# A change to a kernel

A Trainium2 kernel in Tile for eight cores. Each change is traced through the code before it is run; then its result is given, and at the end why.

## The inputs

From the reference program:

~~~python
D_MODEL = 1024
BATCH = 1
SEQ = 1024
DEPTH = 1
MIX_WIDTH = D_MODEL
CONV_CH = MIX_WIDTH // 2
CONV_GROUPS = 8
CONV_WIDTH = 31
RWKV_HEAD = 64
RWKV_CH = MIX_WIDTH - CONV_CH
RWKV_HEADS = RWKV_CH // RWKV_HEAD
LORA_W = 32
LORA_A = 32
LORA_V = 32
LORA_G = 96
RWKV_IN = 3 * RWKV_CH + LORA_W + LORA_A + LORA_G
IN_COLS = 2 * CONV_CH + RWKV_IN
N_GROUPS = 4
EXPERTS_PER_GROUP = 8
N_EXPERTS = N_GROUPS * EXPERTS_PER_GROUP
TOP_K = 2
EXPERT_FF = 512
MOE_BLOCK = 512
PLE_DIM = 256
NORM_EPS = 1e-6
LN_EPS = 1e-5
GN_EPS = 64e-5
kernel_name = "hymba_conformer_rwkv7_hmoe"
~~~

The reference program's inputs, by name, type and shape, before any split over the cores:

~~~text
x: bfloat16 [1, 1024, 1024]
p: bfloat16 [1, 1, 1024, 256]
mix_norm: bfloat16 [1, 1024]
w_in: bfloat16 [1, 1024, 2720]
conv_w: bfloat16 [1, 31, 512]
conv_b: bfloat16 [1, 512]
conv_ln_g: bfloat16 [1, 512]
conv_ln_b: bfloat16 [1, 512]
rwkv_mu: bfloat16 [1, 1696]
rwkv_w0: bfloat16 [1, 512]
rwkv_w2: bfloat16 [1, 32, 512]
rwkv_a0: bfloat16 [1, 512]
rwkv_a2: bfloat16 [1, 32, 512]
rwkv_g2: bfloat16 [1, 96, 512]
rwkv_kk: bfloat16 [1, 512]
rwkv_ka: bfloat16 [1, 512]
rwkv_rk: bfloat16 [1, 8, 64]
rwkv_gn_g: bfloat16 [1, 512]
rwkv_gn_b: bfloat16 [1, 512]
rwkv_v0: bfloat16 [0, 512]
rwkv_v1: bfloat16 [0, 512, 32]
rwkv_v2: bfloat16 [0, 32, 512]
w_out: bfloat16 [1, 1024, 1024]
ffn_norm: bfloat16 [1, 1024]
router_group_w: bfloat16 [1, 1024, 4]
router_group_b: bfloat16 [1, 4]
router_expert_w: bfloat16 [1, 4, 1024, 8]
router_expert_b: bfloat16 [1, 4, 8]
expert_w_gate: bfloat16 [1, 32, 1024, 512]
expert_w_up: bfloat16 [1, 32, 1024, 512]
expert_w_down: bfloat16 [1, 32, 512, 1024]
ple_norm: bfloat16 [1, 1024]
ple_gate_w: bfloat16 [1, 1024, 1024]
ple_proj_w: bfloat16 [1, 256, 1024]
final_norm: bfloat16 [1024]
~~~

## The kernel

This version passes the check below. Parts that the changes do not touch are left out, as marked.

~~~python
import math
import ml_dtypes
import numpy as np
import concourse.bass as bass
from concourse import mybir
from concourse.libnrt import PhysicalAddress, get_dma_mask_from_physical, logical_to_physical_core_id
from concourse.kernels.custom_comms.mesh import tile_mesh_allgather_device, tile_mesh_alltoall_device
F32 = mybir.dt.float32
BF = mybir.dt.bfloat16
I32 = mybir.dt.int32
U32 = mybir.dt.uint32
A = mybir.AluOpType
F = mybir.ActivationFunctionType
RG = [list(range(8))]
CORE = ("core_a", "core_b", "hbm")
DEBUG = ""
CDEC = math.exp(-0.5)
BIG = 1.5 * 2.0 ** 29
def input_shard_spec():
    return {
        "expert_w_gate": (None, CORE, None, None),
        "expert_w_up": (None, CORE, None, None),
        "expert_w_down": (None, CORE, None, None),
    }
# ... lines 25 to 29 left out
    def add(name, arr):
        nonlocal n
        off[name] = (n, n + arr.shape[1])
        n += arr.shape[1]
        cols.append(arr.astype(np.float32))
# ... lines 35 to 52 left out
def kernel(tc, ins, outs):
    nc = tc.nc
    V, S, G, T = nc.vector, nc.scalar, nc.gpsimd, nc.tensor
    pid = nc.partition_id()
    cnp, coff, selnp = _consts()
    NCST = cnp.shape[1]
# ... lines 59 to 63 left out
    with es:
        per = es.enter_context(tc.sbuf_pool(name="per", bufs=1))
        pp = es.enter_context(tc.psum_pool(name="pp", bufs=8))
        dp = es.enter_context(tc.tile_pool(name="dr", bufs=1, space=bass.MemoryType.DRAM))
        def ps(dt=F32):
            return pp.tile([128, 512 if dt == F32 else 1024], dt, name="ps", tag="ps")
        cb = per.tile([128, NCST], BF, name="cb")
        cf = per.tile([128, coff["ones"][1]], F32, name="cf")
        sel = per.tile([24, 8, 128], BF, name="sel")
        def C(name, rows=slice(None), f32=True):
            a, b = coff[name]
            return (cf if f32 else cb)[rows, a:b]
        epsc = per.tile([128, 4], F32, name="epsc")
        V.memset(epsc[:, 0:1], -0.5)
        def rsq(out, in_, n, mul, eps, shape):
            t = per.tile(shape, F32, name="rsq_t", tag="rsq_t")
            V.tensor_scalar(out=t[:], in0=in_, scalar1=mul, scalar2=eps, op0=A.mult, op1=A.add)
            e = epsc[0:shape[0], 0:1]
            if shape[1] > 1:
                e = e.broadcast_to(shape)
            G.tensor_tensor(out=out, in0=t[:], in1=e, op=A.pow)
        cvn = per.tile([128, 8, 64], F32, name="cvn")
        rwn = per.tile([128, 8, 64], F32, name="rwn")
        wp = es.enter_context(tc.sbuf_pool(name="wp", bufs=1))
        weg = wp.tile([128, 4, 8, 512], BF, name="weg")
        weu = [wp.tile([128, 4, 4, 512], BF, name="weu0"), None]
        wo = wp.tile([128, 8, 1024], BF, name="wo")
        xo = wp.tile([128, 1024], BF, name="xo")
        lnb = wp.tile([128, 2, 512], BF, name="lnb")
        hres = wp.tile([128, 1024], F32, name="hres")
        zt = wp.tile([128, 512], BF, name="zt")
        G.memset(zt[:], 0.0)
        pd = [dp.tile([1152, 512], BF, name=f"pd{n}") for n in range(2)]
        td = dp.tile([1024, 1024], BF, name="td")
# ... lines 98 to 104 left out
        xs = pa1.tile([128, 8, 1024], BF, name="xs")
        xv = ins["x"][0].rearrange("(j p) d -> p j d", p=128)
        gcol = pa.tile([128, 8], BF, name="gcol")
        wv = ins["w_in"][0].rearrange("(k p) c -> p k c", p=128)
        wraw = pa1.tile([128, 8, 480], BF, name="wraw")
        D_ = sync.dma_start
        def ldx(*js):
            for j in js:
                D_(out=xs[:, j, :], in_=xv[:, j, :])
        def ldw(t):
            D_(out=wraw[:, :, 64 * t:64 * t + 64], in_=wv[:, :, bass.ds(pid * 64 + t * 512, 64)])
# ... lines 116 to 128 left out
        prow = pa1.tile([16, 128], BF, name="prow")
# ... lines 130 to 138 left out
        V.tensor_copy(out=prow[0:9, 64:128], in_=prow[0:9, 0:64])
        w2a2 = pa.tile([64, 64], BF, name="w2a2")
        D_(out=w2a2[0:32, :], in_=ins["rwkv_w2"][0][:, bass.ds(pid * 64, 64)])
        D_(out=w2a2[32:64, :], in_=ins["rwkv_a2"][0][:, bass.ds(pid * 64, 64)])
        g2 = pa.tile([96, 64], BF, name="g2")
# ... lines 144 to 146 left out
        cwr = pa.tile([32, 64], BF, name="cwr")
        V.memset(cwr[:], 0.0)
        D_(out=cwr[0:31, :], in_=ins["conv_w"][0][:, bass.ds(pid * 64, 64)])
        gnb = pa.tile([128, 2, 64], BF, name="gnb")
        for i, nm in enumerate(("rwkv_gn_g", "rwkv_gn_b")):
            D_(out=gnb[:, i, :], in_=ins[nm][:, bass.ds(pid * 64, 64)].broadcast_to([128, 64]))
        G.tensor_copy(out=cf[:], in_=cb[:, 0:coff["ones"][1]])
        gf = pa.tile([128, 8], F32, name="gf")
        V.tensor_copy(out=gf[:], in_=gcol[:])
        whi = pax.tile([128, 8, 480], BF, name="whi")
        wlo = pax.tile([128, 8, 480], BF, name="wlo")
        def wprep(c0, c1, act):
            for k in range(8):
                if act:
                    S.activation(out=whi[:, k, c0:c1], in_=wraw[:, k, c0:c1], func=F.Copy, scale=gf[:, k:k + 1])
                else:
                    V.tensor_scalar(out=whi[:, k, c0:c1], in0=wraw[:, k, c0:c1], scalar1=gf[:, k:k + 1], scalar2=None, op0=A.mult)
                V.scalar_tensor_tensor(out=wlo[:, k, c0:c1], in0=wraw[:, k, c0:c1], scalar=gf[:, k:k + 1],
                                       in1=whi[:, k, c0:c1], op0=A.mult, op1=A.subtract)
        wprep(320, 480, False)
        xT = pax.tile([128, 8, 1025], BF, name="xT")
        V.memset(xT[:, :, 0:1], 0.0)
        ss = pa.tile([128, 8], F32, name="ss")
        junk = pa1.tile([128, 1024], BF, name="junk")
        idb = C("id", f32=False)
# ... lines 172 to 179 left out
        rstd = pa.tile([128, 8], F32, name="rstd")
        rsq(rstd[:], ss[:], 8, 1.0 / 1024, 1e-6, [128, 8])
        def rows24(src, pool, nm):
            r3 = pool.tile([128, 3, 8], BF, name=nm + "3")
            d = pool.tile([128, 8], F32, name=nm + "d")
            V.tensor_copy(out=r3[:, 0, :], in_=src)
            V.tensor_tensor(out=d[:], in0=src, in1=r3[:, 0, :], op=A.subtract)
            V.tensor_copy(out=r3[:, 1, :], in_=d[:])
            V.tensor_tensor(out=r3[:, 2, :], in0=d[:], in1=r3[:, 1, :], op=A.subtract)
            tp = ps(BF)
            T.transpose(tp[0:24, 0:128], r3[:].rearrange("p a b -> p (a b)"), idb)
            rT = pool.tile([24, 128], BF, name=nm + "T")
            V.tensor_copy(out=rT[:], in_=tp[0:24, 0:128])
            return rT
        rT = rows24(rstd[:], pa, "rs")
        rb = pax.tile([128, 1025], F32, name="rb")
# ... lines 196 to 201 left out
        rf = pax.tile([128, 8, 64], F32, name="rf")
# ... lines 203 to 209 left out
        pc = pa.tile([128, 16], F32, name="pc")
        V.tensor_copy(out=pc[:], in_=tp[:, 0:16])
        ph = pa.tile([128, 8], F32, name="ph")
        V.tensor_scalar(out=ph[:, 0:2], in0=pc[:, 3:5], scalar1=0.5, scalar2=None, op0=A.mult)
        V.tensor_scalar(out=ph[:, 2:3], in0=pc[:, 6:7], scalar1=0.5, scalar2=None, op0=A.mult)
        V.tensor_scalar(out=ph[:, 3:4], in0=pc[:, 6:7], scalar1=-0.5, scalar2=1.0, op0=A.mult, op1=A.add)
# ... lines 216 to 223 left out
        lz = pax.tile([96, 2, 129], F32, name="lz")
        V.memset(lz[:], 0.0)
        V.tensor_tensor(out=lz[:, 0, :], in0=lops[0:96, 0:129], in1=rb[0:96, bass.ds(pid * 128, 129)], op=A.mult)
        V.tensor_tensor(out=lz[0:64, 1, :], in0=lops[0:64, 129:258], in1=rb[0:64, bass.ds(pid * 128, 129)], op=A.mult)
        lzs = pax.tile([96, 2, 128], F32, name="lzs")
        V.tensor_tensor(out=lzs[:], in0=lz[:, :, 0:128], in1=lz[:, :, 1:129], op=A.subtract)
# ... lines 230 to 232 left out
        V.tensor_scalar(out=lzs[:, 0, :], in0=lzs[:, 0, :], scalar1=0.5, scalar2=0.5, op0=A.mult, op1=A.add)
        S.activation(out=lzs[0:32, 1, :], in_=lzs[0:32, 1, :], func=F.Tanh)
        lsend = pa.tile([96, 2, 2, 128], BF, name="lsend")
        V.tensor_copy(out=lsend[:, :, 0, :], in_=lzs[:])
        V.tensor_tensor(out=lsend[:, :, 1, :], in0=lzs[:], in1=lsend[:, :, 0, :], op=A.subtract)
        lall = pa.tile([96, 8, 512], BF, name="lall")
        tile_mesh_allgather_device(tc, lall[:], lsend[:].rearrange("p a b t -> p (a b t)"), "R p f -> S p R f", replica_groups=RG)
        def after(d, dep):
            tc.add_manual_dep(d.ins, dep.ins.name, mybir.DependencyInfo(mybir.DependencyClass.Sync, mybir.DependencyReason.DATA),
                              reason="keep bulk work behind the exchanges")
        def gated(dst, src, dep):
            after(D_(out=dst, in_=src), dep)
        dep = G.tensor_scalar(out=zt[0:1, 0:1], in0=lall[0:1, 0, 0:1], scalar1=0.0, scalar2=None, op0=A.mult)
# ... lines 246 to 251 left out
        rw = wp.tile([128, 8, 36], BF, name="rw")
        rwf = wp.tile([128, 8, 36], F32, name="rwf")
        rbias = wp.tile([128, 36], BF, name="rbias")
        fgc = wp.tile([128, 8], BF, name="fgc")
        fgf = wp.tile([128, 8], F32, name="fgf")
        gnrm = wp.tile([128, 3, 1024], BF, name="gnrm")
# ... lines 258 to 265 left out
        G.tensor_copy(out=fgf[:], in_=fgc[:])
        G.tensor_tensor(out=rwf[:], in0=rw[:], in1=fgf[:].rearrange("p (k o) -> p k o", o=1).broadcast_to([128, 8, 36]), op=A.mult)
# ... lines 268 to 278 left out
        cwc = pcv.tile([128, 32], F32, name="cwc")
        V.memset(cwc[:], 0.0)
        V.tensor_scalar(out=cwc[0:64, 0:31], in0=tp[0:64, 0:31], scalar1=0.5, scalar2=None, op0=A.mult)
        V.tensor_copy(out=cwc[64:128, 1:31], in_=cwc[0:64, 0:30])
        dg = pcv.tile([128, 16, 64], BF, name="dg")
        for s in range(16):
            G.tensor_scalar(out=dg[:, s, :], in0=C("i64", f32=False), scalar1=cwc[:, 30 - 2 * s:31 - 2 * s], scalar2=None, op0=A.mult)
        def proj_unfold(c0, hh):
            o = ps()
            for k in range(8):
                for m, w in enumerate((whi, wlo)):
                    T.matmul(o[:], lhsT=w[:, k, c0:c0 + 128], rhs=xT[:, k, 1 + 512 * hh:513 + 512 * hh],
                             start=(k == 0 and m == 0), stop=(k == 7 and m == 1))
            return o
        def proj_fold(c0):
            o = ps()
            for k in range(8):
                for m, w in enumerate((whi, wlo)):
                    for h in range(2):
                        mv = xT[:, k, 1:1025].rearrange("p (i h q) -> p i h q", i=8, h=2)[:, :, h, :]
                        T.matmul(o[64 * h:64 * h + 64, :], lhsT=w[:, k, c0:c0 + 64], rhs=mv,
                                 start=(k == 0 and m == 0), stop=(k == 7 and m == 1), skip_group_check=True)
            return o
        pa1x.close()
        pr = poolx.enter_context(tc.sbuf_pool(name="pr", bufs=1, side="right", reuse_waits="tile"))
        rmask = pr.tile([128, 8, 64], BF, name="rmask")
        G.memset(rmask[:], 1.0)
        G.memset(rmask[:, :, 0:1], 0.0)
        D = pr.tile([128, 8, 65], F32, name="D")
        G.memset(D[:, :, 0:1], 1.0)
        zsh = [None] * 3
        kk2 = pr.tile([128, 8, 64], F32, name="kk2", tag="tmp", bufs=2)
        for t in (1, 0, 2):
            o = proj_fold(128 + 64 * t)
            zz = pr.tile([128, 8, 65], F32, name="zz", bufs=2)
# ... lines 314 to 317 left out
            zt_ = pr.tile([128, 8, 64], F32, name=f"zs{t}")
# ... lines 319 to 324 left out
        HS = [slice(0, 64), slice(64, 128)]
# ... lines 326 to 329 left out
        kn = pr.tile([128, 8], F32, name="kn")
        V.tensor_scalar(out=kn[:], in0=o[:, 0:8], scalar1=1e-24, scalar2=None, op0=A.max)
        kr = pr.tile([128, 8], F32, name="kr")
        G.tensor_tensor(out=kr[:], in0=kn[:], in1=epsc[:, 0:1].broadcast_to([128, 8]), op=A.pow)
# ... lines 334 to 338 left out
        kkn = pr.tile([128, 8, 64], F32, name="kkn")
        V.scalar_tensor_tensor(out=kkn[:], in0=zk[:], scalar=pc[:, 5:6], in1=kb[:].rearrange("p (i q) -> p i q", i=8), op0=A.mult, op1=A.mult)
        def lora2(row0, wt):
            o = ps()
            for m in range(2):
                for h in range(2):
                    mv = lall[row0:row0 + 32, :, 256 + 128 * m + 64 * h:320 + 128 * m + 64 * h]
                    T.matmul(o[64 * h:64 * h + 64, :], lhsT=wt[row0:row0 + 32, :], rhs=mv, start=m == 0, stop=m == 1, skip_group_check=True)
            return o
        sw = pr.tile([128, 8, 64], F32, name="sw", tag="tmp", bufs=2)
        o = lora2(0, w2a2)
        S.activation(out=sw[:], in_=o[:].rearrange("p (i q) -> p i q", i=8), func=F.Tanh, bias=ph[:, 0:1], scale=0.5)
        tha = pr.tile([128, 8, 64], F32, name="tha")
        o = lora2(32, w2a2)
        S.activation(out=tha[:], in_=o[:].rearrange("p (i q) -> p i q", i=8), func=F.Tanh, bias=ph[:, 1:2], scale=0.5)
        uhi = pcv.tile([128, 32 + 1024], BF, name="uhi")
        ulo = pcv.tile([128, 32 + 1024], BF, name="ulo")
        for u in (uhi, ulo):
            V.memset(u[:, 0:33], 0.0)
        for hh in range(2):
            o = proj_unfold(0, hh)
            zv = pcv.tile([64, 512], F32, name="zv")
            zg = pcv.tile([64, 512], F32, name="zg")
# ... lines 362 to 373 left out
        V.tensor_scalar(out=sw[:], in0=sw[:], scalar1=1.0, scalar2=None, op0=A.add)
        cum = pr.tile([128, 8, 65], F32, name="cum", tag="zz", bufs=2)
        Ei = pr.tile([128, 8, 64], F32, name="Ei")
        AR = pr.tile([128, 8, 128], F32, name="AR")
        BK = pr.tile([128, 8, 128], F32, name="BK")
        t1 = pr.tile([128, 8, 64], F32, name="t1", tag="tmp", bufs=2)
        S.activation(out=t1[:], in_=tha[:], func=F.Identity, scale=ph[:, 2:3], bias=ph[:, 3:4])
        V.tensor_tensor(out=zk[:], in0=zk[:], in1=t1[:], op=A.mult)
        G.tensor_scalar(out=tha[:], in0=tha[:], scalar1=0.5, scalar2=0.5, op0=A.mult, op1=A.add)
        NG = 2
        W = 8 // NG
        GS = [slice(W * g, W * g + W) for g in range(NG)]
# ... lines 386 to 396 left out
        G.tensor_tensor(out=zr[:], in0=zr[:], in1=zk[:], op=A.mult)
        paxx.close()
        pl = poolx.enter_context(tc.sbuf_pool(name="pl", bufs=1, reuse_waits="tile"))
        SC = pl.tile([128, 8, 320], F32, name="SC")
        NA = pr.tile([128, 8, 320], F32, name="NA")
        def scores(i):
            o = ps()
            for hs in HS:
                T.matmul(o[hs, 0:128], lhsT=BK[hs, i, 0:64], rhs=AR[hs, i, :], start=True, stop=True, skip_group_check=True)
                T.matmul(o[hs, 128:256], lhsT=BK[hs, i, 64:128], rhs=AR[hs, i, :], start=True, stop=True, skip_group_check=True)
                T.matmul(o[hs, 256:320], lhsT=AR[hs, i, 0:64], rhs=BK[hs, i, 0:64], start=True, stop=True, skip_group_check=True)
            V.tensor_tensor(out=SC[:, i, :], in0=o[:, 0:320], in1=C("mask"), op=A.mult)
        def natural(i):
            o = ps()
            for hs in HS:
                for c, src in enumerate((BK[hs, i, 0:64], BK[hs, i, 64:128], zvv[hs, i, :], AR[hs, i, 0:64])):
                    T.matmul(o[hs, 64 * c:64 * c + 64], lhsT=src, rhs=C("i64", hs), start=True, stop=True, skip_group_check=True)
            S.copy(out=NA[:, i, 0:256], in_=o[:, 0:256])
        PW = [128, W, 64]
        TTf = pl.tile([128, 8, 64], F32, name="TTf")
        def bc(name):
            a, b = coff[name]
            return cf[:, a:b].rearrange("p (o c) -> p o c", o=1).broadcast_to(PW)
        def mm(pairs):
            o = ps()
            for (L, R, c) in pairs:
                for i in range(W):
                    for hs in HS:
                        T.matmul(o[hs, c * W * 64 + 64 * i:c * W * 64 + 64 * i + 64], lhsT=L(i, hs), rhs=R(i, hs), start=True, stop=True, skip_group_check=True)
            return o
        def at(t):
            return lambda i, hs: t[hs, i, :]
        def half(o, c):
            return o[:, c * W * 64:(c + 1) * W * 64].rearrange("p (i c) -> p i c", i=W)
        def inverse(g):
            gs = GS[g]
            def tl(nm, b=2):
                return pl.tile(PW, F32, name=nm, tag=nm + str(g), bufs=b)
            L, LT = tl("L"), tl("LT")
# ... lines 436 to 441 left out
            for nm in ("o32", "o64"):
                OT = tl("OT")
# ... lines 444 to 459 left out
            for lev in range(2):
                o = mm([(at(OTs[lev]), at(Tm), 0)])
                X = tl("X", 1)
# ... lines 463 to 474 left out
        WU = pl.tile([128, 8, 128], F32, name="WU")
        GT, DH, QT, St = BK[:, :, 64:128], BK[:, :, 0:64], AR[:, :, 0:64], tha
        V.memset(St[0:64, 0, :], 0.0)
        def lakv(g):
            o = ps()
            for i in range(W):
                for hs in HS:
                    T.matmul(o[hs, 64 * i:64 * i + 64], lhsT=SC[hs, W * g + i, 128:192], rhs=NA[hs, W * g + i, 128:192], start=True, stop=True, skip_group_check=True)
            S.copy(out=NA[:, GS[g], 256:320], in_=half(o, 0))
# ... lines 484 to 511 left out
        def scan(i):
            for h, hs in enumerate(HS):
                if i == 7 and h == 1:
                    break
                o = ps()
                T.matmul(o[hs, 0:64], lhsT=GT[hs, i, :], rhs=St[hs, i, :], start=True, stop=True, skip_group_check=True)
                nh, ni = (1, i) if h == 0 else (0, i + 1)
                V.scalar_tensor_tensor(out=St[HS[nh], ni, :], in0=o[hs, 0:64], scalar=D[hs, i, 64:65], in1=DH[hs, i, :], op0=A.mult, op1=A.add)
        def output(i):
# ... lines 521 to 525 left out
            st6 = pl.tile([128, 6], F32, name="st6", bufs=2)
            mv = pl.tile([128, 2], F32, name="mv", bufs=2)
            V.bn_stats(out=st6[:], in_=o[:, 0:64])
            V.bn_aggr(out=mv[:], in_=st6[:])
            rs_ = pl.tile([128, 1], F32, name="rs_", bufs=2)
            rsq(rs_[:], mv[:, 1:2], 1, 1.0, 64e-5, [128, 1])
            y = pl.tile([128, 64], F32, name="y", bufs=2)
            V.scalar_tensor_tensor(out=y[:], in0=o[:, 0:64], scalar=mv[:, 0:1], in1=GG[:, i, :], op0=A.subtract, op1=A.mult)
            V.scalar_tensor_tensor(out=rwn[:, i, :], in0=y[:], scalar=rs_[:], in1=BG[:, i, :], op0=A.mult, op1=A.add)
        def conv_taps():
# ... lines 536 to 542 left out
            cvT = pcv.tile([128, 512], F32, name="cvT")
# ... lines 544 to 552 left out
        def fill(n):
            for _ in range(n):
                next(taps, None)
# ... lines 556 to 566 left out
        live = list(gens)
        while live:
# ... lines 569 to 573 left out
            if not nat_done[0]:
# ... lines 575 to 583 left out
                bon = pl.tile([128, 8], F32, name="bon")
                V.tensor_copy(out=bon[:], in_=o[:, 0:8])
                gt = pr.tile([128, 8, 65], F32, name="gt", tag="zz", bufs=2)
# ... lines 587 to 592 left out
                GG = zk
                BG = Ei
# ... lines 595 to 601 left out
        def step(g, n):
            for _ in range(n):
                next(trs[g], None)
# ... lines 605 to 607 left out
        cr = wp.tile([128, 8, 64], F32, name="cr")
        tile_mesh_alltoall_device(tc, cr[:], cvn[:], replica_groups=RG)
        mTh = wp.tile([128, 4, 128], BF, name="mTh")
        mTl = wp.tile([128, 4, 128], BF, name="mTl")
        cst6 = wp.tile([128, 6], F32, name="cst6")
        cmv = wp.tile([128, 2], F32, name="cmv")
        crs = wp.tile([128, 1], F32, name="crs")
        crf = cr[:].rearrange("p r c -> p (r c)")
        V.bn_stats(out=cst6[:], in_=crf)
        V.bn_aggr(out=cmv[:], in_=cst6[:])
        rsq(crs[:], cmv[:, 1:2], 1, 1.0, 1e-5, [128, 1])
        V.tensor_scalar(out=crf, in0=crf, scalar1=cmv[:, 0:1], scalar2=crs[:], op0=A.subtract, op1=A.mult)
        G.tensor_tensor(out=crf, in0=crf, in1=lnb[:, 0, :], op=A.mult)
        G.tensor_tensor(out=crf, in0=crf, in1=lnb[:, 1, :], op=A.add)
        cth = wp.tile([128, 512], F32, name="cth")
        S.activation(out=cth[:], in_=crf, func=F.Tanh, scale=0.5)
        V.scalar_tensor_tensor(out=crf, in0=cth[:], scalar=1.0, in1=crf, op0=A.add, op1=A.mult)
# ... lines 625 to 657 left out
        if DEBUG == "mix":
            ov = outs[0][0].rearrange("(a p) d -> p a d", p=128)
            dh = per.tile([128, 2, 8, 128], BF, name="dh")
# ... lines 661 to 666 left out
        pb = es.enter_context(tc.sbuf_pool(name="pb", bufs=1, reuse_waits="tile"))
        px1x = contextlib.ExitStack()
        pb1 = px1x.enter_context(tc.sbuf_pool(name="pb1", bufs=1, side="right", reuse_waits="tile"))
        mixr = pb1.tile([128, 8, 64], F32, name="mixr")
# ... lines 671 to 673 left out
        weu[1] = pb.tile([128, 4, 4, 512], BF, name="weu1")
        wed = [pb.tile([128, 4, 4, 512], BF, name=f"wed{n}") for n in range(2)]
        wpg = pb.tile([128, 8, 1024], BF, name="wpg")
        wpp = pb.tile([128, 2, 1024], BF, name="wpp")
        po = pb.tile([128, 256], BF, name="po")
        dep = mixout(mrf, 1.0, 4, hres)
# ... lines 680 to 683 left out
        jk = pb.tile([128, 1024], BF, name="jk")
        s1 = pb.tile([128, 1], F32, name="s1")
        S.activation(out=jk[:], in_=hres[:], func=F.Square, accum_out=s1[:])
        r1 = pb.tile([128, 1], F32, name="r1")
        rsq(r1[:], s1[:], 1, 1.0 / 1024, 1e-6, [128, 1])
        hT = pb1.tile([128, 8, 128], F32, name="hT")
# ... lines 690 to 697 left out
        lg = pb.tile([128, 36], F32, name="lg")
        V.scalar_tensor_tensor(out=lg[:], in0=o[:, 0:36], scalar=r1[:], in1=rbias[:], op0=A.mult, op1=A.add)
        sm = pb.tile([128, 16], F32, name="sm")
        V.reduce_max(out=sm[:, 0:1], in_=lg[:, 0:4], axis=mybir.AxisListType.X)
        V.tensor_scalar(out=sm[:, 1:2], in0=sm[:, 0:1], scalar1=-1.0, scalar2=None, op0=A.mult)
        pen = pb.tile([128, 4], F32, name="pen")
        V.tensor_scalar(out=pen[:], in0=lg[:, 0:4], scalar1=sm[:, 0:1], scalar2=-1e30, op0=A.is_lt, op1=A.mult)
        elm = pb.tile([128, 4, 8], F32, name="elm")
        V.tensor_tensor(out=elm[:], in0=lg[:, 4:36].rearrange("p (g e) -> p g e", g=4), in1=pen[:].rearrange("p (g o) -> p g o", o=1).broadcast_to([128, 4, 8]), op=A.add)
        elf = elm[:].rearrange("p g e -> p (g e)")
        t8 = pb.tile([128, 8], F32, name="t8")
        V.max(out=t8[:], in_=elf)
        ge = pb.tile([128, 4], F32, name="ge")
        S.activation(out=ge[:], in_=lg[:, 0:4], func=F.Exp, bias=sm[:, 1:2], accum_out=sm[:, 2:3])
        V.tensor_tensor(out=sm[:, 3:4], in0=t8[:, 1:2], in1=t8[:, 0:1], op=A.subtract)
        S.activation(out=sm[:, 4:5], in_=sm[:, 3:4], func=F.Exp)
        V.scalar_tensor_tensor(out=sm[:, 5:6], in0=sm[:, 4:5], scalar=1.0, in1=sm[:, 2:3], op0=A.add, op1=A.mult)
        V.reciprocal(out=sm[:, 6:7], in_=sm[:, 5:6])
        V.tensor_tensor(out=sm[:, 7:8], in0=sm[:, 6:7], in1=sm[:, 4:5], op=A.mult)
        gm = pb.tile([128, 2, 32], F32, name="gm")
        V.tensor_scalar(out=gm[:, 0, :], in0=elf, scalar1=t8[:, 0:1], scalar2=sm[:, 6:7], op0=A.is_equal, op1=A.mult)
        V.tensor_scalar(out=gm[:, 1, :], in0=elf, scalar1=t8[:, 1:2], scalar2=sm[:, 7:8], op0=A.is_equal, op1=A.mult)
        gts = pb.tile([128, 8, 4], F32, name="gts")
        V.tensor_tensor(out=gts[:].rearrange("p s e -> p (s e)"), in0=gm[:, 0, :], in1=gm[:, 1, :], op=A.add)
        gr = pb.tile([128, 8, 4], F32, name="gr")
# ... lines 723 to 725 left out
        io64 = wo[:, 0, :].rearrange("p (s a) -> p s a", a=16)
        G.tensor_scalar(out=io64, in0=C("iota", f32=False)[:, 0:64].rearrange("p (s o) -> p s o", o=1).broadcast_to([128, 64, 16]),
                        scalar1=-1.0, scalar2=-1.0, op0=A.mult, op1=A.add)
        tb = pb.tile([128, 1024], BF, name="tb")
        V.scalar_tensor_tensor(out=tb[:], in0=hres[:], scalar=r1[:], in1=gnrm[:, 0, :], op0=A.mult, op1=A.mult)
        def keep_warm(n, dep):
            o = ps()
            for i in range(n):
                after(T.matmul(o[:], lhsT=idb, rhs=wo[:, 6 + i % 2, 0:512], start=True, stop=True, skip_group_check=True), dep)
        mkz = pb.tile([128, 4, 9], BF, name="mkz")
        G.memset(mkz[:, :, 0:1], 0.0)
        rm9 = pb.tile([128, 4, 9], F32, name="rm9")
        G.memset(rm9[:], 1.0)
        G.memset(rm9[:, :, 0:1], 0.0)
        one5 = pb.tile([128, 5], F32, name="one5")
        G.memset(one5[:], 1.0)
        xx5 = pb.tile([128, 5], F32, name="xx5")
        G.memset(xx5[:, 0:1], 0.0)
        os64 = pb.tile([128, 128], BF, name="os64")
        G.memset(os64[:], 1.0 / 64)
        val = pb.tile([128, 2, 2, 16], BF, name="val")
        G.tensor_copy(out=val[:, 0, 0, :], in_=C("pcol", f32=False).broadcast_to([128, 16]))
        G.tensor_copy(out=val[:, 0, 1, :].rearrange("p (a j) -> p a j", a=2), in_=C("jcol", f32=False).rearrange("p (a j) -> p a j", a=1).broadcast_to([128, 2, 8]))
        e64 = pb.tile([128, 4], F32, name="e64")
        G.tensor_scalar(out=e64[:], in0=C("iota", f32=False)[:, 0:4], scalar1=-64.0, scalar2=192.0, op0=A.mult, op1=A.add)
        e1r = pb.tile([1, 4, 8], BF, name="e1r")
        G.tensor_scalar(out=e1r[:], in0=C("iota", f32=False)[0:1, 0:4].rearrange("p (e o) -> p e o", o=1).broadcast_to([1, 4, 8]), scalar1=64.0, scalar2=1.0, op0=A.mult, op1=A.add)
        blk = pb.tile([128, 8], F32, name="blk")
        G.tensor_scalar(out=blk[:], in0=C("e8", f32=False), scalar1=64.0, scalar2=BIG, op0=A.mult, op1=A.add)
        p1024 = pb.tile([128, 2], F32, name="p1024")
        G.tensor_scalar(out=p1024[:, 0:1], in0=C("pcol", f32=False), scalar1=1024.0, scalar2=None, op0=A.add)
        G.tensor_scalar(out=p1024[:, 1:2], in0=C("pcol", f32=False), scalar1=-3072.0, scalar2=None, op0=A.add)
        with tc.collective(replica_groups=RG, shared_outs=[gr[:], td[:]], sems=2) as cc:
            i0 = cc.remote_dma_broadcast_einops(gr[:], gts[:], remote_sem=cc.sems[0], rearrange="R p S f -> S p R f")
            i1 = cc.remote_dma_broadcast_einops(td[:], tb[:], remote_sem=cc.sems[1], repeat="R p f -> S (R p) f")
            cc.wait_inc(cc.sems[0], 16, acquire=[gr[:]])
            cc.wait_inc(cc.sems[1], 16, acquire=[td[:]])
        keep_warm(11, rmm)
        grv = gr[:].rearrange("p j e -> p e j")
        mk = mkz[:, :, 1:9]
        msk = V.tensor_scalar(out=mk, in0=grv, scalar1=0.0, scalar2=None, op0=A.is_gt)
        gated(wed[0][:, 3, :, :], wd[0, 3].rearrange("(k p) d -> p k d", p=128)[:, :, 0:512], msk)
        inc = pb.tile([128, 4, 9], BF, name="inc")
        V.tensor_tensor_scan(out=inc[:].rearrange("p e j -> p (e j)"), data0=rm9[:].rearrange("p e j -> p (e j)"),
                             data1=mkz[:].rearrange("p e j -> p (e j)"), initial=0.0, op0=A.mult, op1=A.add)
# ... lines 771 to 775 left out
        T.matmul(o[:, 64:68], lhsT=os64[:], rhs=inc[:, :, 8], start=True, stop=True, skip_group_check=True)
        keep_warm(8, msk)
        V.tensor_scalar(out=xx5[:, 1:5], in0=o[:, 64:68], scalar1=1.0, scalar2=-65.0 / 128, op0=A.max, op1=A.add)
        V.tensor_scalar(out=xx5[:, 1:5], in0=xx5[:, 1:5], scalar1=12582912.0, scalar2=-12582912.0, op0=A.add, op1=A.add)
        ic = pb.tile([128, 5], F32, name="ic")
        V.tensor_tensor_scan(out=ic[:], data0=one5[:], data1=xx5[:], initial=0.0, op0=A.mult, op1=A.add)
        pad = pb.tile([128, 4], F32, name="pad")
        V.scalar_tensor_tensor(out=pad[:], in0=ic[:, 0:4], scalar=64.0, in1=e64[:], op0=A.mult, op1=A.add)
        sp = pb.tile([128, 4, 8], F32, name="sp")
        V.scalar_tensor_tensor(out=sp[:], in0=o[:, 0:32].rearrange("p (e j) -> p e j", e=4), scalar=64.0,
                               in1=pad[:].rearrange("p (e o) -> p e o", o=1).broadcast_to([128, 4, 8]), op0=A.is_ge, op1=A.mult)
        V.tensor_tensor(out=sp[:], in0=sp[:], in1=o[:, 32:64].rearrange("p (e j) -> p e j", e=4), op=A.add)
        V.tensor_tensor(out=sp[:], in0=sp[:], in1=mk, op=A.mult)
        sab = pb.tile([128, 2, 8], F32, name="sab")
        sabf = sab[:].rearrange("p a j -> p (a j)")
        spj = sp[:].rearrange("p e j -> p j e")
        lob = pb.tile([128, 16], BF, name="lob")
        hif = pb.tile([128, 16], F32, name="hif")
        L = wo[:, 1, :].rearrange("p (s a) -> p s a", a=16)
        def low(a0, a1):
            V.tensor_scalar(out=hif[:, a0:a1], in0=sabf[:, a0:a1], scalar1=-32.5, scalar2=BIG, op0=A.add, op1=A.add)
            V.scalar_tensor_tensor(out=lob[:, a0:a1], in0=hif[:, a0:a1], scalar=BIG, in1=sabf[:, a0:a1], op0=A.subtract, op1=A.subtract)
            V.tensor_tensor(out=L[:, :, a0:a1], in0=io64[:, :, a0:a1], in1=lob[:, a0:a1].rearrange("p (o a) -> p o a", o=1).broadcast_to([128, 64, a1 - a0]), op=A.is_equal)
        V.reduce_max(out=sab[:, 0, :], in_=spj, axis=mybir.AxisListType.X)
        V.reduce_sum(out=sab[:, 1, :], in_=spj, axis=mybir.AxisListType.X)
        V.tensor_tensor(out=sab[:, 1, :], in0=sab[:, 1, :], in1=sab[:, 0, :], op=A.subtract)
        low(0, 8)
        low(8, 16)
        last = [None]
        def tables(blocks, nh, nb, pool, tg):
            nq = nh * nb
            H = pool.tile([128, 16, nq], BF, name="H" + tg)
            V.tensor_tensor(out=H[:], in0=hif[:].rearrange("p (a o) -> p a o", o=1).broadcast_to([128, 16, nq]),
                            in1=blocks.rearrange("p (o q) -> p o q", o=1).broadcast_to([128, 16, nq]), op=A.is_equal)
            HV = pool.tile([128, 2, 16, nq, 2], BF, name="HV" + tg)
            def sums(v):
                for c in range(2):
                    last[0] = V.tensor_tensor(out=HV[:, v, :, :, c], in0=H[:], in1=val[:, v, c, :].rearrange("p (a o) -> p a o", o=1).broadcast_to([128, 16, nq]), op=A.mult)
                o = ps()
                for a in range(16):
                    for h in range(nh):
                        T.matmul(o[64 * h:64 * h + 64, 0:2 * nb], lhsT=L[:, :, a], rhs=HV[:, v, a, nb * h:nb * h + nb, :],
                                 start=a == 0, stop=a == 15, skip_group_check=True)
                fi = pool.tile([64 * nh, nb], F32, name=f"fi{v}" + tg)
                V.reduce_sum(out=fi[:], in_=o[0:64 * nh, 0:2 * nb].rearrange("p (t c) -> p t c", c=2), axis=mybir.AxisListType.X)
                return fi
            return sums
        def grows(fi, n, nb, pool, tg):
            gx = pool.tile([n, nb], I32, name="gx" + tg)
            V.tensor_scalar(out=gx[:], in0=fi[:], scalar1=4096.0, scalar2=1023.0, op0=A.add, op1=A.min)
            return gx
        def srows(fi, n, nb, pool, tg):
            fj = pool.tile([n, 2, nb], F32, name="fj" + tg)
            V.tensor_scalar(out=fj[:, 0, :], in0=fi[:], scalar1=0.0, scalar2=p1024[0:n, 1:2], op0=A.is_equal, op1=A.mult)
            V.scalar_tensor_tensor(out=fj[:, 1, :], in0=fi[:], scalar=4096.0, in1=fj[:, 0, :], op0=A.add, op1=A.add)
            return fj[:, 1, :]
        def halfgate(fi, n, nb, pool, tg):
            hg = pool.tile([n, nb], F32, name="hg" + tg)
            V.tensor_scalar(out=hg[:], in0=fi[:], scalar1=0.5, scalar2=None, op0=A.mult)
            return hg
        IOA = bass.IndirectOffsetOnAxis
        def gather(six, n, c, pool):
            xb = (pool.tile([128, 1024], BF, name="xb", tag="xb", bufs=4) if n == 128 else pool.tile([128, 1024], BF, name="xb", tag="yb", bufs=2))[0:n, :]
            gi = G.indirect_dma_start(out=xb, out_offset=None, in_=td[:, :], in_offset=IOA(ap=six[:, c:c + 1].bitcast(U32), axis=0))
            return xb, gi
        sums = tables(blk[:], 2, 4, pb, "")
        fid = sums(0)
        hv0 = last[0]
        keep_warm(4, hv0)
        bq = pb.tile([1, 40, 4], F32, name="bq")
        after(V.tensor_tensor(out=bq[:], in0=C("iota", f32=False)[0:1, 0:40].rearrange("p (b o) -> p b o", o=1).broadcast_to([1, 40, 4]),
                              in1=ic[0:1, 1:5].rearrange("p (o e) -> p o e", o=1).broadcast_to([1, 40, 4]), op=A.is_ge), hv0)
        be = pb.tile([1, 40], F32, name="be")
        V.reduce_sum(out=be[:], in_=bq[:], axis=mybir.AxisListType.X)
        xi = pb.tile([1, 41], I32, name="xi")
        V.tensor_scalar(out=xi[:, 0:40], in0=be[:], scalar1=3.0, scalar2=None, op0=A.min)
        V.tensor_copy(out=xi[:, 40:41], in_=ic[0:1, 4:5])
        x5 = pb.tile([128, 4, 8], F32, name="x5")
        gab = pb.tile([128, 2, 8], F32, name="gab")
        after(V.tensor_tensor(out=x5[:], in0=sp[:], in1=sab[:, 0:1, :].broadcast_to([128, 4, 8]), op=A.is_equal), hv0)
        V.tensor_tensor(out=x5[:], in0=x5[:], in1=grv, op=A.mult)
        V.reduce_sum(out=gab[:, 0, :], in_=x5[:].rearrange("p e j -> p j e"), axis=mybir.AxisListType.X)
        after(V.reduce_sum(out=gab[:, 1, :], in_=gr[:], axis=mybir.AxisListType.X), hv0)
        V.tensor_tensor(out=gab[:, 1, :], in0=gab[:, 1, :], in1=gab[:, 0, :], op=A.subtract)
        gabf = gab[:].rearrange("p a j -> p (a j)")
        V.tensor_copy(out=val[:, 1, 0, :], in_=gabf)
        V.tensor_tensor(out=val[:, 1, 1, :], in0=gabf, in1=val[:, 1, 0, :], op=A.subtract)
        gx = grows(fid, 128, 4, pb, "")
        xbs = []
        for c in range(4):
            xb, dep = gather(gx, 128, c, pe)
            xbs.append(xb)
        hg = halfgate(sums(1), 128, 4, pb, "")
        sr = srows(fid, 128, 4, pb, "")
        eqo = ps()
        for c in range(4):
            T.matmul(eqo[:, 128 * c:128 * c + 128], lhsT=sr[:, c:c + 1].broadcast_to([128, 128]), rhs=C("id"), start=True, stop=True, skip_group_check=True)
        for e in range(4):
            gated(wed[1][:, e, :, :], wd[0, e].rearrange("(k p) d -> p k d", p=128)[:, :, 512:1024], dep)
        gated(wpp[:], ins["ple_proj_w"][0].rearrange("(k p) d -> p k d", p=128), dep)
        gated(po[:], ins["p"][0, 0][bass.ds(pid * 128, 128), :], dep)
        gated(wpg[:], ins["ple_gate_w"][0].rearrange("(k p) d -> p k d", p=128), dep)
        def flip(xb, n, pool, both=False):
            o = ps(BF)
            for k in range(8):
                T.transpose(o[:, n * k:n * k + n], xb[:, 128 * k:128 * k + 128], idb[0:n, 0:n])
            xbT = pool.tile([128, 8, 128], BF, name="xbT", tag="xbT", bufs=3)[:, :, 0:n]
            ov = o[:, 0:8 * n].rearrange("p (k t) -> p k t", k=8)
            if both:
                V.tensor_copy(out=xbT[:, 0:4], in_=ov[:, 0:4])
                S.copy(out=xbT[:, 4:8], in_=ov[:, 4:8])
            else:
                V.tensor_copy(out=xbT, in_=ov)
            return xbT
        turn_ = [0]
        def gate(xbT, er, n):
            return expand(xbT, er, n, lambda e, k: weg[:, e, k, :])
        def up(xbT, er, n):
            return expand(xbT, er, n, lambda e, k: weu[k // 4][:, e, k % 4, :])
        def expand(xbT, er, n, w):
            oo = ps()
            for k in range(8):
                for h in range(n // 64):
                    T.matmul(oo[64 * h:64 * h + 64, :], lhsT=xbT[:, k, 64 * h:64 * h + 64], rhs=w(er[h], k),
                             start=k == 0, stop=k == 7, skip_group_check=True)
            return oo
        def glu1(og, n):
            tg = wo[0:n, 4 + turn_[0] % 2, :].bitcast(F32)
            turn_[0] += 1
            S.activation(out=tg, in_=og[0:n, :], func=F.Tanh, scale=0.5)
            V.scalar_tensor_tensor(out=tg, in0=tg, scalar=1.0, in1=og[0:n, :], op0=A.add, op1=A.mult)
            return tg
        def glu2(tg, ou, n, pool):
            hd = pool.tile([128, 512], BF, name="hd", tag="hd", bufs=2)[0:n, :]
            V.tensor_tensor(out=hd, in0=tg, in1=ou[0:n, :], op=A.mult)
            return hd
        def turnh(hd, n, pool):
            o = ps(BF)
            for f in range(4):
                T.transpose(o[:, n * f:n * f + n], hd[:, 128 * f:128 * f + 128], idb[0:n, 0:n])
            hT_ = pool.tile([128, 4, 128], BF, name="hT_", tag="hT_", bufs=2)[:, :, 0:n]
            V.tensor_copy(out=hT_, in_=o[:, 0:4 * n].rearrange("p (f t) -> p f t", f=4))
            return hT_
        def down(hT_, hg, er, n, pool):
            yb = pool.tile([128, 2, 512], BF, name="yb", tag="yb", bufs=2)
            for q in range(2):
                o = ps()
                for f in range(4):
                    for h in range(n // 64):
                        T.matmul(o[64 * h:64 * h + 64, :], lhsT=hT_[:, f, 64 * h:64 * h + 64], rhs=wed[q][:, er[h], f, :],
                                 start=f == 0, stop=f == 3, skip_group_check=True)
                S.activation(out=yb[0:n, q, :], in_=o[0:n, :], func=F.Copy, scale=hg)
            return yb[0:n]
        def scatter(yb, sci, eq, pool, fast=False):
            for q in range(2):
                src = yb[:, q, :]
                if eq is not None:
                    o = ps()
                    T.matmul(o[:], lhsT=eq, rhs=src, start=True, stop=True)
                    yc = pool.tile([128, 512], BF, name="yc", tag="yc", bufs=3)
                    (V.tensor_copy if fast else S.copy)(out=yc[:], in_=o[:])
                    src = yc[:]
                G.indirect_dma_start(out=pd[q][:, :], out_offset=IOA(ap=sci.bitcast(U32), axis=0), in_=src, in_offset=None, compute_op=A.add)
        PEE = [mybir.EngineType.PE]
        ntot = nc.values_load(xi[0:1, 40:41], min_val=0, max_val=36)
        with tc.If(ntot > 4):
            V.tensor_scalar(out=hif[:], in0=hif[:], scalar1=-7.0 * 64, scalar2=None, op0=A.add)
            with tc.For_i(4, ntot, 1) as b:
# ... lines 944 to 946 left out
                fx = sx(0)
                xb, _ = gather(grows(fx, 64, 1, pe, "x"), 64, 0, pe)
                rx = pe.tile([64, 1], I32, name="rx")
                V.tensor_copy(out=rx[:], in_=srows(fx, 64, 1, pe, "x"))
                hx = halfgate(sx(1), 64, 1, pe, "x")
                xT_ = flip(xb, 64, pe)
                hd = glu2(glu1(gate(xT_, ex, 64), 64), up(xT_, ex, 64), 64, pe)
                scatter(down(turnh(hd, 64, pe), hx[:], ex, 64, pe), rx[:], None, pe)
        ers = [[bass.ds(nc.values_load(xi[0:1, c:c + 1], min_val=0, max_val=3, engines=PEE), 1), slice(c, c + 1)] for c in range(4)]
        hsp = [cth[:].bitcast(BF), crf.bitcast(BF)]
        after(G.tensor_copy(out=hsp[0], in_=hres[:]), dep)
        G.tensor_tensor(out=hsp[1], in0=hres[:], in1=hsp[0], op=A.subtract)
        EQ = pb.tile([128, 4, 128], BF, name="EQ")
        six = pb.tile([128, 4], I32, name="six")
        def equal_rows():
            for c in range(4):
                V.tensor_scalar(out=EQ[:, c, :], in0=eqo[:, 128 * c:128 * c + 128], scalar1=sr[:, c:c + 1], scalar2=None, op0=A.is_equal)
            du = pb.tile([64, 2, 4], F32, name="du")
            V.reduce_sum(out=du[:, 0, :], in_=EQ[0:64, :, 64:128], axis=mybir.AxisListType.X)
            V.tensor_scalar(out=du[:, 1, :], in0=sr[0:64, :], scalar1=-1.0, scalar2=p1024[0:64, 0:1], op0=A.mult, op1=A.add)
            V.tensor_tensor(out=du[:, 1, :], in0=du[:, 1, :], in1=du[:, 0, :], op=A.mult)
            V.tensor_tensor(out=sr[0:64, :], in0=sr[0:64, :], in1=du[:, 1, :], op=A.add)
            V.tensor_copy(out=six[:], in_=sr)
        xt = flip(xbs[0], 128, pe, True)
        hd, yb = {}, {}
        def late(c):
            scatter(yb.pop(c), six[:, c:c + 1], EQ[:, c, :], pe, c == 3)
        for c in range(4):
            tg = glu1(gate(xt, ers[c], 128), 128)
            if c > 0:
                hT_ = turnh(hd[c - 1], 128, pe)
            if c > 1:
                late(c - 2)
            if c == 0:
                equal_rows()
            hd[c] = glu2(tg, up(xt, ers[c], 128), 128, pe)
            if c < 3:
                xt = flip(xbs[c + 1], 128, pe)
            if c > 0:
                yb[c - 1] = down(hT_, hg[:, c - 1:c], ers[c - 1], 128, pe)
        hT_ = turnh(hd[3], 128, pe)
        late(2)
        yb[3] = down(hT_, hg[:, 3:4], ers[3], 128, pe)
        late(3)
        pex.close()
# ... lines 992 to 998 left out
        poT = pb.tile([128, 2, 128], BF, name="poT")
        o = ps(BF)
        for k in range(2):
            T.transpose(o[:, 128 * k:128 * k + 128], po[:, 128 * k:128 * k + 128], idb)
        S.copy(out=poT[:].rearrange("p k t -> p (k t)"), in_=o[:, 0:256])
        pph = pb.tile([128, 1024], F32, name="pph")
# ... lines 1005 to 1009 left out
        nb_ = pf.tile([128, 1024], BF, name="nb_")
        nT = pf.tile([128, 8, 128], BF, name="nT")
        s4 = pf.tile([128, 2, 4], F32, name="s4")
        rr = pf.tile([128, 2], F32, name="rr")
        NS = [slice(0, 512), slice(512, 1024)]
        QS = [slice(256 * q, 256 * q + 256) for q in range(4)]
        og = [ps(), ps()]
        hp = [ps() for _ in range(4)]
        def hq(q):
            return hp[q][:, 0:256]
# ... lines 1020 to 1022 left out
        def total(q):
            for r in range(8):
                T.matmul(hq(q), lhsT=idb, rhs=yr[:, q // 2, r, 256 * (q % 2):256 * (q % 2) + 256], start=False, stop=False, skip_group_check=True)
            V.tensor_tensor(out=nb_[:, QS[q]], in0=hq(q), in1=gnrm[:, 1, QS[q]], op=A.mult)
            S.activation(out=jk[:, QS[q]], in_=hq(q), func=F.Square, accum_out=s4[:, 0, q:q + 1])
        def turn(q):
            o = ps(BF)
            for k in range(2):
                T.transpose(o[:, 128 * k:128 * k + 128], nb_[:, 256 * q + 128 * k:256 * q + 128 * k + 128], idb)
            V.tensor_copy(out=nT[:, 2 * q:2 * q + 2, :].rearrange("p k t -> p (k t)"), in_=o[:, 0:256])
        def logits(q):
            for m, ms in enumerate(NS):
                for k in (2 * q, 2 * q + 1):
                    T.matmul(og[m][:], lhsT=nT[:, k, :], rhs=wpg[:, k, ms], start=k == 0, stop=k == 7)
# ... lines 1037 to 1050 left out
        V.reduce_sum(out=s1[:], in_=s4[:, 0, :], axis=mybir.AxisListType.X)
        rsq(rr[:, 0:1], s1[:], 1, 4.0 / 1024, 4e-6, [128, 1])
        tqs = [pf.tile([128, 256], F32, name=f"tq{q}") for q in range(4)]
        tbs = [pf.tile([128, 256], BF, name=f"tb{q}") for q in range(4)]
# ... lines 1055 to 1060 left out
        h3g = pf.tile([128, 512], F32, name="h3g")
        for q in (2, 3):
            V.tensor_tensor(out=h3g[:, 256 * q - 512:256 * q - 256], in0=hq(q), in1=gnrm[:, 2, QS[q]], op=A.mult)
        V.reduce_sum(out=s1[:], in_=s4[:, 1, :], axis=mybir.AxisListType.X)
        rsq(rr[:, 1:2], s1[:], 1, 1.0 / 1024, 1e-6, [128, 1])
        ov = outs[0][0].rearrange("(r p) d -> p r d", p=128)
        obs = [pf.tile([128, 512], BF, name=f"ob{n}") for n in range(2)]
# ... lines 1068 to 1090 left out
~~~

## The check

Each version is built for the chip and then run in the instruction-level simulator with its race detector on. The run must end, and the outputs must be finite and agree with the reference within bounds. A version can fail by a data race, a semaphore race, a deadlock, NaN or inf, wrong values, a read of memory that it has not written, or a refusal by the build. The simulator fills memory that was never written with NaN and refuses most reads of bytes that still belong to an earlier tile. Tile gives a tile its slot at its first write; tiles of one tag take their slots in the order in which the code first writes them, while other ready work may be reordered; a deadlock over slots is found when the kernel is built.

## Change 1, to the kernel above

~~~diff
--- before.py
+++ after.py
@@ -755,6 +755,9 @@
         p1024 = pb.tile([128, 2], F32, name="p1024")
         G.tensor_scalar(out=p1024[:, 0:1], in0=C("pcol", f32=False), scalar1=1024.0, scalar2=None, op0=A.add)
         G.tensor_scalar(out=p1024[:, 1:2], in0=C("pcol", f32=False), scalar1=-3072.0, scalar2=None, op0=A.add)
+        sel16 = pb.tile([16, 8], F32, name="sel16")
+        idp = C("id", slice(0, 16))[:, 0:16].rearrange("p (q c) -> p q c", c=2)
+        G.tensor_tensor(out=sel16[:], in0=idp[:, :, 0], in1=idp[:, :, 1], op=A.add)
         with tc.collective(replica_groups=RG, shared_outs=[gr[:], td[:]], sems=2) as cc:
             i0 = cc.remote_dma_broadcast_einops(gr[:], gts[:], remote_sem=cc.sems[0], rearrange="R p S f -> S p R f")
             i1 = cc.remote_dma_broadcast_einops(td[:], tb[:], remote_sem=cc.sems[1], repeat="R p f -> S (R p) f")
@@ -813,25 +816,26 @@
                     last[0] = V.tensor_tensor(out=HV[:, v, :, :, c], in0=H[:], in1=val[:, v, c, :].rearrange("p (a o) -> p a o", o=1).broadcast_to([128, 16, nq]), op=A.mult)
                 o = ps()
                 for a in range(16):
-                    for h in range(nh):
-                        T.matmul(o[64 * h:64 * h + 64, 0:2 * nb], lhsT=L[:, :, a], rhs=HV[:, v, a, nb * h:nb * h + nb, :],
-                                 start=a == 0, stop=a == 15, skip_group_check=True)
-                fi = pool.tile([64 * nh, nb], F32, name=f"fi{v}" + tg)
-                V.reduce_sum(out=fi[:], in_=o[0:64 * nh, 0:2 * nb].rearrange("p (t c) -> p t c", c=2), axis=mybir.AxisListType.X)
-                return fi
+                    T.matmul(o[0:2 * nq, 0:64], lhsT=HV[:, v, a, :, :], rhs=L[:, :, a], start=a == 0, stop=a == 15)
+                x = pool.tile([2 * nq, 64], F32, name=f"x{v}" + tg)
+                V.tensor_copy(out=x[:], in_=o[0:2 * nq, 0:64])
+                o = ps()
+                for h in range(nh):
+                    T.matmul(o[64 * h:64 * h + 64, 0:nb], lhsT=x[:], rhs=sel16[0:2 * nq, nb * h:nb * h + nb], start=True, stop=True, skip_group_check=True)
+                return o[0:64 * nh, 0:nb]
             return sums
         def grows(fi, n, nb, pool, tg):
             gx = pool.tile([n, nb], I32, name="gx" + tg)
-            V.tensor_scalar(out=gx[:], in0=fi[:], scalar1=4096.0, scalar2=1023.0, op0=A.add, op1=A.min)
+            V.tensor_scalar(out=gx[:], in0=fi, scalar1=4096.0, scalar2=1023.0, op0=A.add, op1=A.min)
             return gx
         def srows(fi, n, nb, pool, tg):
             fj = pool.tile([n, 2, nb], F32, name="fj" + tg)
-            V.tensor_scalar(out=fj[:, 0, :], in0=fi[:], scalar1=0.0, scalar2=p1024[0:n, 1:2], op0=A.is_equal, op1=A.mult)
-            V.scalar_tensor_tensor(out=fj[:, 1, :], in0=fi[:], scalar=4096.0, in1=fj[:, 0, :], op0=A.add, op1=A.add)
+            V.tensor_scalar(out=fj[:, 0, :], in0=fi, scalar1=0.0, scalar2=p1024[0:n, 1:2], op0=A.is_equal, op1=A.mult)
+            V.scalar_tensor_tensor(out=fj[:, 1, :], in0=fi, scalar=4096.0, in1=fj[:, 0, :], op0=A.add, op1=A.add)
             return fj[:, 1, :]
         def halfgate(fi, n, nb, pool, tg):
             hg = pool.tile([n, nb], F32, name="hg" + tg)
-            V.tensor_scalar(out=hg[:], in0=fi[:], scalar1=0.5, scalar2=None, op0=A.mult)
+            V.tensor_scalar(out=hg[:], in0=fi, scalar1=0.5, scalar2=None, op0=A.mult)
             return hg
         IOA = bass.IndirectOffsetOnAxis
         def gather(six, n, c, pool):
@@ -841,7 +845,6 @@
         sums = tables(blk[:], 2, 4, pb, "")
         fid = sums(0)
         hv0 = last[0]
-        keep_warm(4, hv0)
         bq = pb.tile([1, 40, 4], F32, name="bq")
         after(V.tensor_tensor(out=bq[:], in0=C("iota", f32=False)[0:1, 0:40].rearrange("p (b o) -> p b o", o=1).broadcast_to([1, 40, 4]),
                               in1=ic[0:1, 1:5].rearrange("p (o e) -> p o e", o=1).broadcast_to([1, 40, 4]), op=A.is_ge), hv0)
@@ -867,18 +870,17 @@
             xbs.append(xb)
         hg = halfgate(sums(1), 128, 4, pb, "")
         sr = srows(fid, 128, 4, pb, "")
-        eqo = ps()
-        for c in range(4):
-            T.matmul(eqo[:, 128 * c:128 * c + 128], lhsT=sr[:, c:c + 1].broadcast_to([128, 128]), rhs=C("id"), start=True, stop=True, skip_group_check=True)
+        keep_warm(4, hv0)
         for e in range(4):
             gated(wed[1][:, e, :, :], wd[0, e].rearrange("(k p) d -> p k d", p=128)[:, :, 512:1024], dep)
         gated(wpp[:], ins["ple_proj_w"][0].rearrange("(k p) d -> p k d", p=128), dep)
         gated(po[:], ins["p"][0, 0][bass.ds(pid * 128, 128), :], dep)
         gated(wpg[:], ins["ple_gate_w"][0].rearrange("(k p) d -> p k d", p=128), dep)
+        flipped = [None]
         def flip(xb, n, pool, both=False):
             o = ps(BF)
             for k in range(8):
-                T.transpose(o[:, n * k:n * k + n], xb[:, 128 * k:128 * k + 128], idb[0:n, 0:n])
+                flipped[0] = T.transpose(o[:, n * k:n * k + n], xb[:, 128 * k:128 * k + 128], idb[0:n, 0:n])
             xbT = pool.tile([128, 8, 128], BF, name="xbT", tag="xbT", bufs=3)[:, :, 0:n]
             ov = o[:, 0:8 * n].rearrange("p (k t) -> p k t", k=8)
             if both:
@@ -953,14 +955,13 @@
                 hd = glu2(glu1(gate(xT_, ex, 64), 64), up(xT_, ex, 64), 64, pe)
                 scatter(down(turnh(hd, 64, pe), hx[:], ex, 64, pe), rx[:], None, pe)
         ers = [[bass.ds(nc.values_load(xi[0:1, c:c + 1], min_val=0, max_val=3, engines=PEE), 1), slice(c, c + 1)] for c in range(4)]
-        hsp = [cth[:].bitcast(BF), crf.bitcast(BF)]
-        after(G.tensor_copy(out=hsp[0], in_=hres[:]), dep)
-        G.tensor_tensor(out=hsp[1], in0=hres[:], in1=hsp[0], op=A.subtract)
         EQ = pb.tile([128, 4, 128], BF, name="EQ")
         six = pb.tile([128, 4], I32, name="six")
         def equal_rows():
             for c in range(4):
-                V.tensor_scalar(out=EQ[:, c, :], in0=eqo[:, 128 * c:128 * c + 128], scalar1=sr[:, c:c + 1], scalar2=None, op0=A.is_equal)
+                w_ = V.tensor_scalar(out=EQ[:, c, :], in0=eqo[:, 128 * c:128 * c + 128], scalar1=sr[:, c:c + 1], scalar2=None, op0=A.is_equal)
+                if c == 0:
+                    after(w_, flipped[0])
             du = pb.tile([64, 2, 4], F32, name="du")
             V.reduce_sum(out=du[:, 0, :], in_=EQ[0:64, :, 64:128], axis=mybir.AxisListType.X)
             V.tensor_scalar(out=du[:, 1, :], in0=sr[0:64, :], scalar1=-1.0, scalar2=p1024[0:64, 0:1], op0=A.mult, op1=A.add)
@@ -968,6 +969,12 @@
             V.tensor_tensor(out=sr[0:64, :], in0=sr[0:64, :], in1=du[:, 1, :], op=A.add)
             V.tensor_copy(out=six[:], in_=sr)
         xt = flip(xbs[0], 128, pe, True)
+        eqo = ps()
+        for c in range(4):
+            T.matmul(eqo[:, 128 * c:128 * c + 128], lhsT=sr[:, c:c + 1].broadcast_to([128, 128]), rhs=C("id"), start=True, stop=True, skip_group_check=True)
+        hsp = [cth[:].bitcast(BF), crf.bitcast(BF)]
+        after(G.tensor_copy(out=hsp[0], in_=hres[:]), flipped[0])
+        G.tensor_tensor(out=hsp[1], in0=hres[:], in1=hsp[0], op=A.subtract)
         hd, yb = {}, {}
         def late(c):
             scatter(yb.pop(c), six[:, c:c + 1], EQ[:, c, :], pe, c == 3)
~~~

### Trace

**Step 1. The diff by hunk.**
- Before the collective: `sel16` [16, 8] F32 in `pb`, built by one GpSimd add from two strided views of `cf`.
- `sums`: operand roles swap. One PSUM tile holds [2*nq, 64], `x{v}` [2*nq, 64] F32 copies it, and a second PSUM tile receives matmuls against `sel16`. The return value is a PSUM view instead of tile `fi`.
- `grows`, `srows`, `halfgate`: `fi[:]` becomes `fi`.
- `keep_warm(4, hv0)` moves from after `sums(0)` to after `srows`.
- `eqo` moves below `flip(xbs[0])`; `flip` records its last transpose in `flipped[0]`.
- The `hsp` copies move below `eqo` and hang on `flipped[0]`, not `dep`. The first EQ write also hangs on it.

**Step 2. What does `sel16` hold?** `C("id", slice(0, 16))` selects `cf`, which is filled by `G.tensor_copy(out=cf[:], in_=cb[:, 0:coff["ones"][1]])`. The old `rhs=C("id")` already read that block as F32. Taking columns 0:16 as (q c) gives `idp[p, q, c] = id[p, 2q+c]`, so the sum is 1 exactly when p//2 = q. Row 0 has its one in column 0, row 7 in column 3, row 15 in column 7. All three operands are [16, 8] F32 in SBUF, which GpSimd may access. Pool reads after earlier Pool writes stay in partitions 0-15, which belong to core 0. The PE reader comes through a Tile dependency.

**Step 3. Does the swapped product keep its meaning?** For `blk`, nh=2 and nb=4, so nq=8. Previously out[s, (q c)] was the sum over a and p of L[p,s,a]*HV[p,v,a,q,c]. Now `lhsT=HV[:, v, a, :, :]` has 16 contiguous columns and `rhs=L[:, :, a]` has 64 columns at step 16, giving out[(q c), s]. At a=0 `start` clears the bits; a=7 adds; at a=15 `stop` ends the group. Output is partitions 0-15, columns 0:64 of one bank. No other group is open in that tile, so nothing clears the bits midway. Each column was formerly computed for its own half h; now all eight q share one L, and L does not depend on h. The same numbers appear, transposed.

**Step 4. Second product.** `lhsT=x[:]` is [16, 64] and `rhs=sel16[0:16, 4h:4h+4]` is [16, 4]. For h=0, out[s, q] = x[2q,s]+x[2q+1,s] for q=0..3 in partitions 0-63. For h=1, q=4..7 go to partitions 64-127. This equals the old reduction over c and the old half placement. In the loop the consumers use n=64 and nb=1, so the call must have nh=1 and nq=1: x is [2, 64], and `sel16[0:2, 0:1]` is [1, 1]; the sum is again both rows. The call itself is in lines 944-946, left out.

Is precision lost? Both operands are F32, so dtypes agree. Row numbers are small integers and empty slots give exact zero, so `is_equal` with 0.0 still marks padding. A gate is a high plus a low bf16 part, kept separately in F32 `x` before the add. The former F32 identity product on `sr` needed the same exactness, since its result was compared with `is_equal`.

**Step 5. Do the two halves disturb each other's PSUM bits?** The Trainium skill's PSUM page gives the zero region as bank by written quadrants. h=0 writes quadrants 0-1 and h=1 quadrants 2-3, so neither start clears the other's. Both use row position 0 because x and sel16 start at partition 0, so this is not the row-tile case that page warns of. Output starts 0 and 64 are legal column positions; `lora2` shows K=32 with M=64 placed at 64h.

**Step 6. Are the PSUM consumers legal?** All readers of the returned view are VectorE. `grows` has one PSUM input. `srows` first uses PSUM plus the SBUF scalar `p1024`, then PSUM `fi` plus SBUF `fj[:, 0, :]`. `halfgate` has one. VectorE may take one PSUM tensor input, so the limit is kept. GpSimd gathers read SBUF `gx`, not PSUM. Within the view all 128 rows by 4 columns (64 by 1 in the loop) are written.

**Step 7. Can the longer-lived PSUM tile exhaust eight slots?** `fid` lives from `sums(0)` to `srows(fid)`. First writes in order: product tile 0, fid, product tile 1, gate tile, keep_warm. Product tile 0 is freed by the `x0` copy. The `x1` copy and `halfgate` need nothing from later tiles. At most about four are live. In the loop `fx` is likewise read by `srows` before `sx(1)`. `eqo` formerly stayed live across the loop; it no longer does. No cycle over slots follows.

**Step 8. New SBUF names.** `x0`, `x1` take 256 B per partition each and `sel16` 32 B, while two small `fi` tiles leave. The loop gets two more under tag "x": `x0x`, `x1x`. No printed tile bears those names. `x0` and `x1` are written in full by the copy before the matmul reads them. The pool total cannot be formed; growth is about half a KiB per pool.

**Step 9. Does the moved `eqo` read a changed `sr`?** `sr = srows(fid, ...)` is final before the If. Loop iterations call `srows` with other tiles. The matmuls on `sr` are coded before the loop that calls `equal_rows`, whose `V.tensor_tensor(out=sr[0:64, :], ...)` is the first change, so Tile orders that write after the reads. The closure finds `eqo` bound, because its call at c=0 comes later.

**Step 10. Which transpose do the new dependencies name?** A flip in the conditional loop sets `flipped[0]`, but `xt = flip(xbs[0], 128, pe, True)` overwrites it outside the If. The `hsp` copy sees that last transpose (k=7). At c=0 `equal_rows()` runs before `flip(xbs[1])`, so its edge names the same earlier instruction. Could GpSimd then block itself? The flip needs gather 0, coded on GpSimd before the copy; scatters come after. VectorE's edge waits for PE transposes that need no later VectorE result. Both edges point backward. The use of `.ins` on a transpose's result matches that on a matmul's in `keep_warm`.

**Step 11. Moved `hsp`.** `cth` and `crf` are overwritten later than before, and `hres` has no printed write between the places. Their consumers are past `pex.close()`, in left-out lines, after the new position too. The dropped `dep` edge was pacing; bytes are ordered by tile accesses.

**Step 12. Moved keep_warm.** It reads `wo` rows 6-7, while `glu1` writes rows 4-5 and `L` is row 1. `hv0` was captured right after `sums(0)`, so its edge still points to an earlier VectorE instruction.

**Step 13. Weighing.** No fault was followed to an end. The riskiest new access is VectorE reading `fid` from PSUM after `sums(1)` has run; it is closed by the eight `ps` slots and the tile being held until its last reader, `srows`. What remains is the three-dimensional stationary pattern and the unseen space total. The forecast is a pass.

Verdict before the run: it passes the check (chance of passing: 83 in 100).

### Result

The version passed the check.

## Why change 1 passed

A near version deadlocked:

~~~text
concourse.bass_interp.DeadlockException: Deadlock detected!
Tile ps_2120 (needed by I-2090, BassTileConditionalBlock from kernel.py::946) is waiting for a slot of tag 'ps' (without tag= or offset=, a tile's tag is its name) of pool 'pp' (bufs=8); only 1 of that tag's slots is held (by ps_2059), but this control-flow block can't start until as many are free as its body uses.
If the tiles on a line above must be live at the same time, raise bufs= for their tag or give some of them another tag.
Core 0, ins I-2279, InstMatmult from kernel.py::886 deadlocked waiting for instruction I-2225, InstMatmult from kernel.py::930 to start in instruction I-2279
[cut]
~~~

From that version to this one:

~~~diff
--- before.py
+++ after.py
@@ -871,7 +871,4 @@
         hg = halfgate(sums(1), 128, 4, pb, "")
         sr = srows(fid, 128, 4, pb, "")
-        eqo = ps()
-        for c in range(4):
-            T.matmul(eqo[:, 128 * c:128 * c + 128], lhsT=sr[:, c:c + 1].broadcast_to([128, 128]), rhs=C("id"), start=True, stop=True, skip_group_check=True)
         keep_warm(4, hv0)
         for e in range(4):
@@ -973,4 +970,7 @@
             V.tensor_copy(out=six[:], in_=sr)
         xt = flip(xbs[0], 128, pe, True)
+        eqo = ps()
+        for c in range(4):
+            T.matmul(eqo[:, 128 * c:128 * c + 128], lhsT=sr[:, c:c + 1].broadcast_to([128, 128]), rhs=C("id"), start=True, stop=True, skip_group_check=True)
         hsp = [cth[:].bitcast(BF), crf.bitcast(BF)]
         after(G.tensor_copy(out=hsp[0], in_=hres[:]), flipped[0])
~~~

The place most likely to break is the life of `eqo` across `tc.If(ntot > 4)`. The message states the rule: a control-flow block "can't start until as many are free as its body uses". The printed body writes six `ps` tiles (one each in `flip`, `gate`, `up`, `turnh`; two in `down`), plus two per `sums` call if `sx` is `tables`' function, whose lines are left out: ten, which must reuse the slots of `bufs=8`. Seven free slots were not enough and this version does start, so the block needs all eight.

In the near version `eqo = ps()` stood before the block, while its first reader hung on `after(w_, flipped[0])`. `flipped[0]` is the last transpose of `flip(xbs[0], 128, pe, True)`, coded after the block, so its tile comes after the block's in tag order. The block waited for the one held slot (`ps_2059`, taken as `eqo` because moving its lines alone removes the deadlock), that slot for the EQ write, the write for the transpose, the transpose for the block.

This version writes `eqo` after that flip, so `eqo` holds no slot over the block. The EQ edge points to earlier code in both versions. Before the change, `eqo` also stood before the block, but the EQ writes had no edge on the flip and could be scheduled ahead of the block.

Counted from the hunk headers, line 946 of the near version is `with tc.If(ntot > 4):`, line 886 is the transpose in `flip` and line 930 is the matmul in `down`. A transpose waiting for a matmul of `down` fits the last link, the flip after the block waiting for the block's body.

On a chip. No chip run of this version is shown, and a pass in the simulator leaves that open.

The trace in hindsight. The deciding point is where `eqo` is first written relative to the block. Step 7 counts live tiles but not the free slots that the block demands, and step 10's "Both edges point backward" is true of the deadlocked version as well, so it could not decide. Step 7 is false in "`eqo` formerly stayed live across the loop": the message shows one held slot stops the block, and the old body already used six printed tiles plus likely one per `sums` call, eight of eight. The old EQ writes therefore likely ran before the block. Step 10 is false in "scatters come after": the loop's `scatter(down(turnh(hd, 64, pe), ...` is coded before the `hsp` copy. Step 13 put the risk on `fid`, not on `eqo`'s place against the block. In step 4, "[1, 1]" can only mean the two values of `sel16[0:2, 0:1]`; its shape is [2, 1]. Steps 4, 7 and 8 take `sx` and its tag from left-out lines; step 2 takes the identity from `_consts`. The pass settles for the simulator the space total and the stationary pattern left open in step 13.

To carry over. When an edge makes a PSUM tile's reader wait for work coded after a conditional block, check that the tile's first write is also after the block, since by the message the block starts only when as many slots of the tag are free as its body uses.
